# A change to a kernel

A Trainium2 kernel in raw Bass. Each change is traced through the code before it is run; then its result is given, and at the end why.

## The inputs

From the reference program:

~~~python
D_MODEL = 2048
BATCH = 1
SEQ = 256
DEPTH = 2
HEAD_DIM = 128
A_HEADS = 6
A_HALF = HEAD_DIM // 2
A_WIDTH = A_HEADS * HEAD_DIM
B_HEADS = 6
B_WIDTH = B_HEADS * HEAD_DIM
B_Q_RANK = 512
B_KV_RANK = 256
IDX_HEADS = 16
IDX_DIM = 64
TOPK_MAX = 256
C_GROUPS = 4
C_GROUP_DIM = 128
C_WIDTH = C_GROUPS * C_GROUP_DIM
CHUNK = 128
MIX_WIDTH = A_WIDTH + B_WIDTH + C_WIDTH
IN_SIZES = (A_WIDTH, A_WIDTH, A_WIDTH, B_Q_RANK, B_KV_RANK, IDX_DIM, IDX_HEADS, C_WIDTH, C_WIDTH)
IN_COLS = sum(IN_SIZES)
MEM_LEN = 256
X_HEADS = 4
X_DIM = 128
FFN_HIDDEN = ((-(-8 * D_MODEL // 3) + 255) // 256) * 256
REL_BUCKETS = 32
REL_MAX_DIST = 128
REL_HEADS = A_HEADS + B_HEADS
Q_BLOCK = 128
EPS = 1e-6
DEPTH_2 = 1
HEAD_DIM_2 = 64
N_Q_HEADS = D_MODEL // 128
N_KV_HEADS = 4
Q_PER_KV = N_Q_HEADS // N_KV_HEADS
ATTN_W = N_Q_HEADS * HEAD_DIM_2
KV_W = N_KV_HEADS * HEAD_DIM_2
WINDOW = 128
BLOCK = 128
SSM_W = D_MODEL // 2
GROUP = 16
N_GROUPS = SSM_W // GROUP
STATE = 64
NORM_EPS = 1e-6
def setup_inputs(seed=0):
    out = dict(first_inputs(seed))
    for name, value in second_inputs(seed + 1).items():
        if name != "x":
            out[name + "_2"] = value
    return out
def setup_inputs(seed=0):
    import zlib
    import numpy as np
    out = dict(_drawn_inputs(seed))
    spreads = {}
    factors = {'c_ln_g': 2.932,
     'c_ln_b': 6.368,
     'norm_w_2': 8.0,
     'q_norm_w_2': 8.0,
     'k_norm_w_2': 8.0,
     'sinks_2': 8.0,
     'A_re_2': 64.0,
     'A_im_2': 64.0,
     'log_dt_2': 64.0,
     'B_re_2': 64.0,
     'B_im_2': 64.0,
     'C_re_2': 64.0,
     'C_im_2': 64.0,
     'b_glu_2': 53.093}
    for name, (base, spread) in spreads.items():
        noise = np.random.default_rng([zlib.crc32(name.encode()), seed]).standard_normal(out[name].shape)
        drawn = base * np.exp(spread * noise) if base else spread * noise
        out[name] = __import__('jax').numpy.asarray(drawn.astype(out[name].dtype))
    for name, factor in factors.items():
        out[name] = (out[name] * factor).astype(out[name].dtype)
    return out
~~~

## The kernel

This version passes the check below. Parts that the changes do not touch are left out, as marked.

~~~python
import math
from contextlib import ExitStack
import concourse.bass as bass
import numpy as np
from concourse import mybir
F32 = mybir.dt.float32
F32R = mybir.dt.float32r
ALU = mybir.AluOpType
ACT = mybir.ActivationFunctionType
AX = mybir.AxisListType
P = 128
D = 2048
KD = D // P
T = 256
NT = T // P
L = 2
# ... lines 17 to 19 left out
FF = 5632
# ... lines 21 to 24 left out
W = 512
SLOTS = 4
# ... lines 27 to 31 left out
        self.unit, self.index = unit, index
        self.packed = name in PACKED or form == "F"
        self.ku = KU * W // width if self.packed else KU
        self.units = kchunks // self.ku
        self.parity, self.turn = index % 2, index // 2
        self.end = unit + self.units
        self.blocks = width // P
def plan(specs):
    groups, unit = {}, 0
# ... lines 41 to 45 left out
NJ = FF // W
# ... lines 47 to 70 left out
LG, LU = plan(LAYER)
# ... lines 72 to 90 left out
def woven(groups, steps):
    units = [("unit", g, n) for g in groups for n in range(g.units)]
# ... lines 93 to 97 left out
    assert not left
    return out
# ... lines 100 to 106 stand in the diff
    for name in MIXING:
        at += LG[name].units
# ... lines 109 to 155 left out
LTP = numbered(LTURNS)
NTP = len(LTP)
NCT = 8
# ... lines 159 to 206 left out
class Pos:
    def __init__(self, layer, turn=None):
        self.layer, self.turn = layer, turn
    def n(self, kind, count):
        per, step, before = COUNTS[kind] if isinstance(kind, str) else (kind, 0, 0)
        if self.layer is None:
            return count
        value = self.layer * per + (before + count)
        return value if self.turn is None or not step else self.turn * step + value
# ... lines 216 to 234 left out
def build(nc, stream, x, mem, x_cols, mem_cols, params, rows, post_g, sparams, sinks, onehot, rel, b_rows, c_pack, out,
          toep_scratch, mem_scratch, turn_scratch, map_scratch, b_scratch, u_scratch):
    ctx = ExitStack()
    with ctx:
# ... lines 239 to 241 left out
        def at_offset(name, offset, shape, dt=F32):
            return nc.alloc_sbuf_tensor_at(name, shape, dt, offset=offset)
# ... lines 244 to 256 left out
        xh, xl = xhl[:, :, 0, :], xhl[:, :, 1, :]
        y_at = place[0]
        y = sb("y", [P, NT, D])
        mixT = at_offset("mixT", y_at, [P, KD, T])
        par_at = place[0]
        par = sb("par", [P, NPC])
        row_at = place[0]
        row = sb("row", [P, NBR])
        gpost_at = place[0]
        gpost = sb("gpost", [P, D])
        bias_at = place[0]
# ... lines 268 to 280 left out
        qp_at = place[0]
# ... lines 282 to 284 left out
        r_at = place[0]
# ... lines 286 to 297 left out
        cqh = sb("cqh", [P, 4, T], F32R)
# ... lines 299 to 303 left out
        junk = at_offset("junk", r_at, [P, D])
# ... lines 305 to 311 stand in the diff
        turn_a = at_offset("turn_a", made_at, [P, 4, T])
# ... lines 313 to 316 left out
        ctmp = [at_offset(f"ctmp{n}", made_at + 4096 * n, [P, 4 * NCT, 32]) for n in range(2)]
        assert made_at + 24576 <= place[0] + 4096
        b_raw = at_offset("b_raw", made_at, [P, 8 * P])
# ... lines 320 to 337 stand in the diff
        memT = at_offset("memT", qp_at, [P, KD, T])
        xT = at_offset("xT", y_at, [P, KD, T])
        memkv = at_offset("memkv", r_at + 8192, [P, L, 2, 4 * T])
# ... lines 341 to 350 left out
        r_at = qp_at + 16384
# ... lines 352 to 397 left out
        unit_used = sem("unit_used")
        acc_read = [sem(f"acc_read{n}") for n in range(2)]
# ... lines 400 to 420 left out
        par_loaded = sem("par_loaded")
# ... lines 422 to 433 left out
        x_hi = sem("x_hi")
# ... lines 435 to 469 left out
        gated = sem("gated")
        sums_made = sem("sums_made")
        sums_high = sem("sums_high")
        sums_low = sem("sums_low")
        mixed_made = sem("mixed_made")
        mixed_high = sem("mixed_high")
        mixed_done = sem("mixed_done")
        part_copied = sem("part_copied")
        gate_sums = sem("gate_sums")
        gate_acts = sem("gate_acts")
# ... lines 480 to 513 left out
        turns_stored = [sem(f"turns_stored{n}") for n in range(2)]
# ... lines 515 to 523 left out
        ss, rs = small[:, 0:2], small[:, 2:4]
# ... lines 525 to 555 left out
        def take_turn(pe, pos, turn):
            pe.wait_ge(tp_read[turn % 2], pos.n("turn2", turn // 2 + 1))
            return tp[turn % 2]
        def see_turn(eng, pos, turn):
            eng.wait_ge(tp_full, pos.n("turn", turn + 1))
            return tp[turn % 2]
        def after_turn(eng, pos, turn):
            eng.wait_ge(tp_read[turn % 2], pos.n("turn2", turn // 2 + 2))
        def see_group(eng, pos, g):
            eng.wait_ge(unit_used, pos.n("unit", g.end + SLOTS))
            return (acc if g.form == "T" else accC)[g.parity]
        def after_units(eng, pos, j, n):
            eng.wait_ge(unit_used, pos.n("unit", LG[f"gate{j}"].unit + n + SLOTS))
        def seven_banks(j):
            g, up = LG[f"gate{j}"], LG[f"up{j}"]
            first, second = acc[g.parity], acc[up.parity]
            late, early = [tp[(LTP["h0"] + n) % 2][:, :, :].rearrange("p (a b) t -> p a (b t)", b=2) for n in range(2)]
# ... lines 573 to 582 stand in the diff
        def after_group(eng, pos, g):
            eng.wait_ge(acc_read[g.parity], pos.n("acc", g.turn + 2))
# ... lines 585 to 613 left out
        def _(sp):
# ... lines 615 to 638 left out
        def _(pe):
            def product(pos, g, a_h, a_l, only=None, quad_ready=None, unit_ready=None, also_read=None,
                        chunk_ready=None, begin=0):
                a = (acc if g.form == "T" else accC)[g.parity]
                for n in range(begin, g.units) if only is None else (only,):
# ... lines 644 to 653 left out
                    for k in range(g.ku):
# ... lines 655 to 658 left out
                        high, low = part_of(hi[s], g, k), part_of(lo[s], g, k)
# ... lines 660 to 699 left out
            def last_product(pos, g, a_h, a_l, also_read=None):
# ... lines 701 to 704 left out
                for t in range(NT):
                    for n in range(early, g.units):
# ... lines 707 to 720 left out
                        if t == NT - 1:
                            last.then_inc(unit_used, 1)
                    if t == 0:
                        last.then_inc(first_tile, 1)
            def unit_product(pos, g, n, t, a_h, a_l):
                if n == 0 and t == 0:
                    pe.wait_ge(acc_read[g.parity], pos.n("acc", g.turn + 1))
# ... lines 728 to 736 left out
                if t == NT - 1:
                    last.then_inc(unit_used, 1)
            def side_product(pos, g, n, a_h, a_l, chunk_ready=None):
# ... lines 740 to 752 left out
                last.then_inc(unit_used, 1)
            def transposes(pos, turn, blocks, begins=True, ends=True):
                o = take_turn(pe, pos, turn) if begins else tp[turn % 2]
                for c, t, src in blocks:
                    last = nc.tensor.transpose(o[:, c, t * P:(t + 1) * P], src, ident[:, :])
                if ends:
                    last.then_inc(tp_full, 1)
# ... lines 760 to 773 left out
            def stay_warm(into, src, n):
                for _ in range(n):
                    nc.tensor.matmul(acc[into][:, 0, :], src[:, 0, 0:P], src[:, 0:2, :], start=True, stop=True)
            FILL_IN = {0: (1, 0, 0), 1: (0, 3, 1), 2: (0, 0, 0)}
            def raw_start(pos, k, tag, turns, g):
                src = cqh if k else h2h
                before, between, behind = FILL_IN[k]
                a = (acc if g.form == "T" else accC)[g.parity]
                by_tile = g.form == "T"
                def tile(o, q, t, chunks=range(4)):
# ... lines 784 to 787 left out
                def quad(q):
# ... lines 789 to 804 left out
                def whole_unit(n):
# ... lines 806 to 820 left out
                    last.then_inc(unit_used, 1)
# ... lines 822 to 829 left out
                pe.wait_ge(acc_read[g.parity], pos.n("acc", g.turn + 1))
# ... lines 831 to 917 left out
            for layer in range(L):
# ... lines 919 to 1034 left out
                branch_products(pos, 0, "wo", xh, xl, lambda q: pe.wait_ge(mix_split, pos.n(4, q + 1)))
# ... lines 1036 to 1090 left out
                    x_out(1, i)
                branch_products(pos, 1, "xo", cqh, cql)
# ... lines 1093 to 1109 stand in the diff
                    nc.tensor.matmul(o, ah, b[0], start=start, stop=False)
                    nc.tensor.matmul(o, ah, b[1], start=False, stop=False)
                    return nc.tensor.matmul(o, al, b[0], start=False, stop=stop)
                def seven(pos, j, n, o, enter=None):
                    u = LG[f"gate{j}"].unit + 2 * n
                    s, m = u % SLOTS, n // 2
                    begin, end = n == 0, n == 6
# ... lines 1117 to 1131 stand in the diff
                    three(o["q6"], *mixed[2], t2, begin, end)
                    if enter is not None:
# ... lines 1134 to 1136 left out
                    if first_turn(pos, j) and n == 0:
                        eight(pos, j, 1, o, 0)
                        after_turn(pe, pos, LTP["h0"])
                        three(o["q3"], *mixed[0], b22, True, False).then_inc(unit_used, 2)
                        eight(pos, j, 1, o, 1)
                    else:
                        last.then_inc(unit_used, 1)
                        for k in range(2):
                            eight(pos, j, n + 1, o, k)
                def eight(pos, j, n, o, k):
# ... lines 1147 to 1156 left out
                    if not (first_turn(pos, j) and n == 1 and k == 0):
                        last.then_inc(unit_used, 1)
                def gate_up(pos, j):
                    g, up = LG[f"gate{j}"], LG[f"up{j}"]
                    o = seven_banks(j)
                    def enter():
                        if first_turn(pos, j):
                            across(pos, 0)
                        pe.wait_ge(acc_read[up.parity], pos.n("acc", up.turn + 1))
                    pe.wait_ge(acc_read[g.parity], pos.n("acc", g.turn + 1))
                    if first_turn(pos, j):
                        after_turn(pe, pos, LTP["fpre2"])
                        after_turn(pe, pos, LTP["fpre3"])
                    else:
# ... lines 1171 to 1202 stand in the diff
            pos = Pos(L)
# ... lines 1204 to 1303 left out
            def ahead(self, pos, g, limit=LU + SLOTS):
                while self.next < min(g.end + self.LEAD, limit):
                    self.split(pos, self.next)
                    self.next += 1
            def before(self, pos, g, n, limit):
                while self.next < min(g.unit + n + 1 + self.LEAD, limit):
                    self.split(pos, self.next)
                    self.next += 1
# ... lines 1312 to 1314 left out
        def _(act):
            def split(pos, u):
                s, (quad, part) = u % SLOTS, quad_of(pos, u)
                act.wait_ge(raw_loaded[s], pos.n("raw", 16 * (u // SLOTS + 1)))
                act.wait_ge(unit_used, pos.n("unit", u + 1))
                if part == 1:
                    act.wait_ge(sums_made, pos.n("quad", quad))
# ... lines 1322 to 1328 stand in the diff
                a = see_group(act, pos, g)
# ... lines 1330 to 1348 left out
            def across_high(pos, tag, turns, gain, g):
                for q in range(4):
# ... lines 1351 to 1355 left out
                    last.then_inc(x_hi, 1)
# ... lines 1357 to 1545 left out
            for layer in range(L):
# ... lines 1547 to 1555 left out
                for step, *at in MIX:
                    if step == "unit":
                        units.before(pos, *at, LU + SLOTS)
                    elif step == "out":
# ... lines 1560 to 1571 left out
                        if name in ("cua", "cub"):
                            halves_ = [lg[0][:, 2 * n:2 * n + 2, :] for n in range(2)]
# ... lines 1574 to 1679 left out
                def x_high(m, i):
                    act.wait_ge(x_values, pos.n(4, 2 * m + i + 1))
                    part = values_of(i)[:, 2 * m:2 * m + 2, :]
                    nc.scalar.activation(cqh[:, 2 * m:2 * m + 2, i * P:(i + 1) * P], part, ACT.Copy).then_inc(x_hi, 1)
# ... lines 1684 to 1702 left out
                def gate(pos, j):
                    g = LG[f"gate{j}"]
                    units.ahead(pos, g)
                    a = see_group(act, pos, g)
                    if j:
                        act.wait_ge(gated, pos.n("gated", j))
                    else:
                        act.wait_ge(in_roots, pos.n("norm", 3 * NT))
                    for t in range(NT):
                        last = nc.scalar.activation(sg[:, t, :], a[:, t, :], ACT.Silu, scale=rs[:, t:t + 1])
# ... lines 1713 to 1719 stand in the diff
                    after_units(act, pos, j, 14)
                    nc.scalar.activation(sg[:, 0, :], seven_banks(j)["p1"], ACT.Copy).then_inc(part_copied, 1)
                    units.ahead(pos, LG[f"up{j}"])
                    act.wait_ge(gate_sums, pos.n("seven", j))
                    for t in range(NT):
                        last = nc.scalar.activation(sg[:, t, :], sg[:, t, :], ACT.Silu, scale=rs[:, t:t + 1])
                    last.then_inc(gate_acts, 1)
# ... lines 1727 to 1752 stand in the diff
                    units.next = LG[f"down{NJ - 4}_3"].end + units.LEAD
                    for j in (NJ - 2, NJ - 1):
                        gate_up(pos, j)
                else:
                    act.dma_start(craw[:, :, :, :].rearrange("p m s w -> p (m s w)"), c_pack).then_inc(craw_loaded, 16)
                    for j in range(1, NJ):
                        c = j - 2
                        makes = 0 <= c < NCT
                        if j == NJ - 1:
                            for n in range(2):
                                act.wait_ge(turns_stored[n], 16 * (NCT // 2))
                            act.dma_start(b_raw[:, :], b_rows).then_inc(b_loaded, 16)
                        if makes:
                            if c == 0:
                                act.wait_ge(maps_made, 1)
                            for half in range(2):
                                units.before(pos, LG[f"gate{j}"], 2 * half, LU + SLOTS)
                                act.drain()
                                for b in range(2 * half, 2 * half + 2):
                                    n = 4 * c + b
                                    nc.scalar.activation(turn_a[:, b, :], iota[:, :], ACT.Copy, scale=ssm[:, 3, n:n + 1])
# ... lines 1774 to 1784 stand in the diff
                            elif c > 1:
# ... lines 1786 to 1813 stand in the diff
                                          maps[:, :, :, :].rearrange("p m s w -> p (m s w)")).then_inc(maps_stored, 16)
                squares_out(pos, 2, [LG[f"down{NJ - 1}_{n}"] for n in range(4)], added=True)
                units.new_layer()
            pos = Pos(L)
            def ahead(name):
                units.ahead(pos, SG[name], SU)
# ... lines 1820 to 1854 left out
            for step, *at in SMIX:
# ... lines 1856 to 1958 left out
                elif step == "ys_high":
                    n = at[0]
                    half = slice(4 * n, 4 * n + 4)
                    act.wait_ge(skipped, NCT - 1 + n)
# ... lines 1963 to 1989 left out
        def _(dve):
            def split(pos, u):
                s, (quad, part) = u % SLOTS, quad_of(pos, u)
                if part == 0:
# ... lines 1994 to 2013 stand in the diff
                for t in range(NT):
# ... lines 2015 to 2018 left out
                for q in range(4):
                    if q >= 2:
                        units.before(pos, g, 2 * q - 4, g.end)
                    dve.wait_ge(x_hi, pos.n("hi", HIS.get(f"{tag}{q}", q) + 1))
# ... lines 2023 to 2104 left out
            def raw_norm(pos, k, tag, turns, gain, g, add=False):
                o = tp[turns[f"{tag}0"] % 2]
                def low(c, part, high):
# ... lines 2108 to 2113 left out
                by_tile = g.form == "T"
# ... lines 2115 to 2288 left out
            for layer in range(L):
# ... lines 2290 to 2484 left out
                dve.wait_ge(unit_used, pos.n("unit", xq.unit + 6 + SLOTS))
# ... lines 2486 to 2511 left out
                def x_low(m, i):
                    dve.wait_ge(x_hi, pos.n("hi", HIS[f"xV{2 * m + i}"] + 1))
                    part = acc[xq.parity][:, i, :].rearrange("p (a b) -> p a b", b=P)[:, 2 * m:2 * m + 2, :]
                    rows_ = slice(i * P, (i + 1) * P)
                    nc.vector.tensor_tensor(cql[:, 2 * m:2 * m + 2, rows_], part,
                                            cqh[:, 2 * m:2 * m + 2, rows_].bitcast(F32), ALU.subtract).then_inc(x_split, 1)
# ... lines 2518 to 2535 left out
                raw_norm(pos, 2, "fpre", LTP, lambda c: pcol("f_pre_g", c), LG["gate0"])
# ... lines 2537 to 2543 stand in the diff
                    g = LG[f"up{j}"]
                    units.ahead(pos, g)
                    if j == 0:
                        dve.wait_ge(in_roots, pos.n("norm", 3 * NT))
# ... lines 2548 to 2572 stand in the diff
                        return halves_.rearrange("p (m c) t -> p m c t", c=4)[:, :, 0:2, :]
                    units.ahead(pos, LG["gate0"])
                    for c in range(2):
                        nc.vector.tensor_tensor(x_whole[:, :, c, :], whole(xh)[:, :, c, :].bitcast(F32),
                                                whole(xl)[:, :, c, :].bitcast(F32), ALU.add)
                    units.before(pos, LG["up0"], 0, LU + SLOTS)
                    dve.drain()
                    a11, a21 = [x_whole[:, :, 0, t * P:(t + 1) * P] for t in range(NT)]
                    a12, a22 = [x_whole[:, :, 1, t * P:(t + 1) * P] for t in range(NT)]
                    nc.vector.tensor_tensor(x_mixed[:, 3, :, :], a11, a21, ALU.subtract)
                    nc.vector.tensor_tensor(x_mixed[:, 1, :, :], a22, a21, ALU.subtract)
                    dve.drain()
                    nc.vector.tensor_tensor(x_mixed[:, 2, :, :], a22, x_mixed[:, 3, :, :], ALU.add)
                    dve.drain()
# ... lines 2587 to 2631 stand in the diff
                    with dve.Fori(1, (NJ - 1) // 2 - 1) as turn:
# ... lines 2633 to 2637 left out
                else:
# ... lines 2639 to 2654 left out
                    for j in range(1, NJ):
# ... lines 2656 to 2661 left out
                        elif c < NCT:
# ... lines 2663 to 2668 left out
                            for b, s in enumerate(range(4 * c, 4 * c + 4)):
                                nc.vector.scalar_tensor_tensor(turn_a[:, b, :], iota[:, :], ssm[:, 4, s:s + 1],
                                                               turn_a[:, b, :], ALU.mult, ALU.subtract)
                            units.before(pos, g, 5, LU + SLOTS)
# ... lines 2673 to 2687 stand in the diff
            def ahead(name):
                units.ahead(pos, SG[name], SU)
# ... lines 2690 to 2694 left out
            nc.vector.tensor_copy(rs_wide2[:, :, :], rs.unsqueeze(2).to_broadcast([P, NT, P])).then_inc(rs_spread, 1)
# ... lines 2696 to 2888 left out
            for n in range(4):
# ... lines 2890 to 2896 left out
                gate = gsv[:, :, n * W:(n + 1) * W]
# ... lines 2898 to 2900 left out
                nc.vector.tensor_tensor(part, part, gate, ALU.add).then_inc(merged_done, 1)
# ... lines 2902 to 2918 left out
        def _(pool):
# ... lines 2920 to 2933 left out
            def load_parameters(at, row_):
                pool.dma_start(par[:, :], params[at:at + P, :]).then_inc(par_loaded, 16)
                pool.dma_start(row[:, :], rows[row_:row_ + 1, :].to_broadcast([P, NBR])).then_inc(par_loaded, 16)
# ... lines 2937 to 2939 left out
            pool.dma_start(toep_scratch[row_:16 * row_].rearrange("(p w) -> p w", w=row_),
                           toep_scratch[0:row_].unsqueeze(0).to_broadcast([15, row_])).then_inc(toep_spread, 16)
# ... lines 2942 to 2946 left out
            def load_biases(first, final):
                pool.wait_ge(toep_spread, 16)
                for b in range(first, final):
                    pool.wait_ge(unit_used, MU + 5 + 3 * b + SLOTS)
                    load_bias(b)
            for layer in range(L):
                pos = Pos(layer)
                def load_gain(k):
                    if k:
# ... lines 2956 to 2961 stand in the diff
                def norm(k):
# ... lines 2963 to 3006 left out
                if layer + 1 < L:
                    pool.wait_ge(unit_used, pos.n("unit", LG[f"down{NJ - 2}_3"].end + SLOTS))
# ... lines 3009 to 3014 left out
            pool.dma_start(sink[:, :], sinks.to_broadcast([P, NQ])).then_inc(sink_loaded, 16)
# ... lines 3016 to 3039 left out
PAIRED = tuple(f"gate{j}" for j in range(1, NJ))
# ... lines 3041 to 3051 left out
def across(rows):
    return np.asarray(rows).T.reshape(KD, P, T).transpose(1, 0, 2).reshape(P, KD * T)
# ... lines 3054 to 3130 left out
def kernel(**inputs):
    from concourse import bacc
    from concourse.bass_utils import run_bass_kernel_spmd
    a = {n: np.asarray(v) for n, v in inputs.items()}
    stream = [units_of(a["x_wkv"][l][:, n].reshape(D, W), MG[f"mem_{'kv'[n]}{l}"]) for l in range(L) for n in range(2)]
# ... lines 3136 to 3144 stand in the diff
    arrays = {
# ... lines 3146 to 3173 left out
~~~

## The check

Each version is built for the chip and then run in the instruction-level simulator with its race detector on. The run must end, and the outputs must be finite and agree with the reference within bounds. A version can fail by a data race, a semaphore race, a deadlock, NaN or inf, wrong values, a read of memory that it has not written, or a refusal by the build. The simulator fills memory that was never written with NaN and refuses most reads of bytes that still belong to an earlier tile.

## Change 1, to the kernel above

~~~diff
--- before.py
+++ after.py
@@ -100,7 +100,7 @@
 QUADS = {LG[f"gate{j}"].unit + 4 * m + k: (4 * (j - 1) + m + 1, k)
          for j in range(1, NJ) for m in range(4) for k in range(2)}
 def quad_of(pos, u):
-    return QUADS.get(u, (0, None)) if pos.layer == 0 else (0, None)
+    return QUADS.get(u, (0, None)) if pos.layer in range(L) else (0, None)
 MIX_ORDER = (2, 0, 1, 3)
 def mixing_steps():
     ends, at = {}, 0
@@ -305,7 +305,7 @@
         qxT = at_offset("qxT", r_at + 8192, [P, HX, T])
         gu = at_offset("gu", r_at, [P, 2 * NT, W])
         sg = gu[:, 0:NT, :]
-        hm = [at_offset(f"hm{n}", r_at + 4096 * (2 - n), [P, NT, W]) for n in range(2)]
+        hm = at_offset("hm", r_at + 8192, [P, NT, W])
         rsb = sb("rsb", [P, T])
         rs_wide = sb("rs_wide", [P, NT, P])
         made_at = r_at + 12288
@@ -320,18 +320,22 @@
         b_half = [at_offset(f"b_half{n}", made_at + 4096 * (1 + n), [P, 8 * P], F32R) for n in range(2)]
         hTh = at_offset("hTh", qp_at, [P, 4, T], F32R)
         hTl = at_offset("hTl", qp_at + 4096, [P, 4, T], F32R)
-        h2h = at_offset("h2h", qp_at + 10240, [P, 4, T], F32R)
-        h2l = at_offset("h2l", row_at + (-row_at) % 512, [P, 4, T], F32R)
+        h2_at = par_at + (-par_at) % 512
+        h2h = at_offset("h2h", h2_at, [P, 4, T], F32R)
+        h2l = at_offset("h2l", h2_at + 4096, [P, 4, T], F32R)
+        assert h2_at + 8192 <= gpost_at
         part_u = at_offset("part_u", r_at + 8192, [P, W])
-        sums_at = r_at + 12288
-        sums = at_offset("sums", sums_at, [P, 3, W])
-        sums_h = at_offset("sums_h", sums_at + 6144, [P, 3, W], F32R)
-        sums_l = at_offset("sums_l", sums_at + 12288, [P, 3, W], F32R)
-        x_whole = at_offset("x_whole", sums_at, [P, 4, 2, T])
-        x_mixed = at_offset("x_mixed", sums_at + 8192, [P, 4, 4, P])
-        x_mixed_h = at_offset("x_mixed_h", sums_at + 18432, [P, 4, 4, P], F32R)
-        x_mixed_l = at_offset("x_mixed_l", sums_at + 26624, [P, 4, 4, P], F32R)
-        assert sums_at + 34816 <= nc.sbuf_usable_end - 64
+        free_at = r_at + 12288
+        sums_at = [(free_at, free_at + 6144, free_at + 12288), (qp_at + 8192, bias_at, bias_at + 6144)]
+        mixed_at = [(free_at + 18432, free_at + 26624), (r_at + 36864, gpost_at)]
+        assert qp_at + 14336 <= r_at and free_at + 34816 <= nc.sbuf_usable_end - 64
+        sums = [at_offset(f"sums{l}", sums_at[l][0], [P, 3, W]) for l in range(L)]
+        sums_h = [at_offset(f"sums_h{l}", sums_at[l][1], [P, 3, W], F32R) for l in range(L)]
+        sums_l = [at_offset(f"sums_l{l}", sums_at[l][2], [P, 3, W], F32R) for l in range(L)]
+        x_whole = at_offset("x_whole", y_at, [P, 4, 2, T])
+        x_mixed = at_offset("x_mixed", y_at + 8192, [P, 4, 4, P])
+        x_mixed_h = [at_offset(f"x_mixed_h{l}", mixed_at[l][0], [P, 4, 4, P], F32R) for l in range(L)]
+        x_mixed_l = [at_offset(f"x_mixed_l{l}", mixed_at[l][1], [P, 4, 4, P], F32R) for l in range(L)]
         toep = at_offset("toep", bias_at, [12, TOEP])
         oneh = at_offset("oneh", bias_at + 6144, [32, TOEP])
         relt = at_offset("relt", bias_at + 7680, [32, 12])
@@ -573,10 +577,8 @@
             return {"p1": first[:, 0, :], "q6": first[:, 1, :], "q7": second[:, 0, :], "q5": second[:, 1, :],
                     "p2": early[:, 0, :], "q4": early[:, 1, :], "q3": late[:, 0, :], "q8": late[:, 1, :],
                     "q75": second[:, :, :], "p2q4": early, "q3q8": late}
-        def hidden_halves(layer, j):
-            if layer == 0:
-                return (h2h, h2l) if j % 2 else (hTh, hTl)
-            return (h2h, h2l) if j == NJ - 1 else (hTh, hTl)
+        def hidden_halves(j):
+            return (h2h, h2l) if j % 2 else (hTh, hTl)
         def qk_part(name):
             first = 4 * int(name[2]) + 2 * "ab".index(name[3])
             return (QA if first < HA else kaT)[:, first % HA:first % HA + 2, :]
@@ -1093,17 +1095,14 @@
                 ready = raw_start(pos, 2, "fpre", LTP, LG["gate0"])
                 def across(pos, j):
                     pe.wait_ge(gated, pos.n("gated", j + 1))
-                    src = hm[j % 2] if layer else hm[0]
-                    transposes(pos, LTP[f"h{j}"], [(c, t, src[:, t, c * P:(c + 1) * P])
+                    transposes(pos, LTP[f"h{j}"], [(c, t, hm[:, t, c * P:(c + 1) * P])
                                                    for c in range(4) for t in range(NT)])
                 def down(pos, j):
                     after_turn(pe, pos, LTP[f"h{j}"])
                     for n in range(4):
-                        if n == 3 and j == NJ - 2 and layer:
-                            across(pos, NJ - 1)
-                        elif n == 2 and not layer:
+                        if n == 2:
                             across(pos, j + 1)
-                        product(pos, LG[f"down{j}_{n}"], *hidden_halves(layer, j))
+                        product(pos, LG[f"down{j}_{n}"], *hidden_halves(j))
                 def first_turn(pos, j):
                     return j == 1 and pos.turn is None
                 def three(o, ah, al, b, start, stop):
@@ -1117,15 +1116,15 @@
                     near, far = slice(0, P), slice(P, 2 * P)
                     b11, b21 = [(hi[s][:, k, :], lo[s][:, k, :]) for k in range(KU)]
                     b22, t4 = [(hi[s + 1][:, k, :], lo[s + 1][:, k, :]) for k in range(KU)]
-                    t1, t3, t2 = [(sums_h[:, k, :], sums_l[:, k, :]) for k in range(3)]
-                    mixed = [(x_mixed_h[:, k, m, :], x_mixed_l[:, k, m, :]) for k in range(4)]
+                    t1, t3, t2 = [(sums_h[layer][:, k, :], sums_l[layer][:, k, :]) for k in range(3)]
+                    mixed = [(x_mixed_h[layer][:, k, m, :], x_mixed_l[layer][:, k, m, :]) for k in range(4)]
                     pe.wait_ge(split_done, pos.n("unit", u + 1 + SLOTS))
                     three(o["p1"], xh[:, 2 * n, near], xl[:, 2 * n, near], b11, begin, end)
                     three(o["p2"], xh[:, 2 * n + 1, near], xl[:, 2 * n + 1, near], b21, begin, False).then_inc(unit_used, 1)
                     pe.wait_ge(split_done, pos.n("unit", u + 2 + SLOTS))
                     three(o["q4"], xh[:, 2 * n + 1, far], xl[:, 2 * n + 1, far], t4, begin, False)
                     if first_turn(pos, j) and n == 0:
-                        pe.wait_ge(mixed_done, 1)
+                        pe.wait_ge(mixed_done, pos.n(1, 1))
                     else:
                         three(o["q3"], *mixed[0], b22, begin, False)
                     pe.wait_ge(sums_low, pos.n("quad", 4 * (j - 1) + m + 1))
@@ -1171,32 +1170,20 @@
                         after_turn(pe, pos, LTP[f"h{j - 1}"])
                     for n in range(0, 8, 2):
                         seven(pos, j, n, o, None if n else enter)
-                def hidden(pos, j):
-                    product(pos, LG[f"gate{j}"], xh, xl)
-                    across(pos, j - 1)
-                    product(pos, LG[f"up{j}"], xh, xl)
-                    down(pos, j - 1)
                 product(pos, LG["gate0"], xh, xl, chunk_ready=ready, begin=4 // KU)
                 product(pos, LG["up0"], xh, xl)
-                if layer:
-                    with pe.Fori(0, (NJ - 1) // 2 - 1) as turn:
-                        for j in (1, 2):
-                            hidden(Pos(layer, turn), j)
-                    for j in (NJ - 2, NJ - 1):
-                        hidden(pos, j)
-                else:
+                for j in (1, 2):
+                    gate_up(pos, j)
+                    down(pos, j - 1)
+                with pe.Fori(1, (NJ - 1) // 2 - 1) as turn:
                     for j in (1, 2):
-                        gate_up(pos, j)
-                        down(pos, j - 1)
-                    with pe.Fori(1, (NJ - 1) // 2 - 1) as turn:
-                        for j in (1, 2):
-                            gate_up(Pos(layer, turn), j)
-                            down(Pos(layer, turn), j - 1)
-                    for j in (NJ - 2, NJ - 1):
-                        gate_up(pos, j)
-                        down(pos, j - 1)
+                        gate_up(Pos(layer, turn), j)
+                        down(Pos(layer, turn), j - 1)
+                for j in (NJ - 2, NJ - 1):
+                    gate_up(pos, j)
+                    down(pos, j - 1)
                 after_turn(pe, pos, LTP[f"h{NJ - 1}"])
-                halves_ = hidden_halves(layer, NJ - 1)
+                halves_ = hidden_halves(NJ - 1)
                 for n in range(3):
                     product(pos, LG[f"down{NJ - 1}_{n}"], *halves_)
                 last_product(pos, LG[f"down{NJ - 1}_3"], *halves_)
@@ -1322,7 +1309,7 @@
                 w = width_of(pos, u)
                 nc.scalar.activation(hi[s][:, :, 0:w], raw[s][:, :, 0:w], ACT.Copy).then_inc(hi_done, 1)
                 if part == 1:
-                    nc.scalar.activation(sums_h[:, :, :], sums[:, :, :], ACT.Copy).then_inc(sums_high, 1)
+                    nc.scalar.activation(sums_h[pos.layer][:, :, :], sums[pos.layer][:, :, :], ACT.Copy).then_inc(sums_high, 1)
             units = Splitter(split)
             def copy_group(pos, g, out, func=ACT.Copy):
                 units.ahead(pos, g)
@@ -1713,7 +1700,7 @@
                     last.then_inc(acc_read[g.parity], 1)
                 def across(pos, j):
                     o = see_turn(act, pos, LTP[f"h{j}"])
-                    nc.scalar.activation(hidden_halves(layer, j)[0][:, :, :], o[:, :, :], ACT.Copy).then_inc(x_hi, 1)
+                    nc.scalar.activation(hidden_halves(j)[0][:, :, :], o[:, :, :], ACT.Copy).then_inc(x_hi, 1)
                 def gate_up(pos, j):
                     units.before(pos, LG[f"gate{j}"], 13, LU + SLOTS)
                     act.wait_ge(gated, pos.n("gated", j))
@@ -1727,26 +1714,13 @@
                     units.ahead(pos, LG[f"down{j - 1}_1"])
                     across(pos, j)
                     units.ahead(pos, LG[f"down{j - 1}_3"])
-                def hidden(pos, j):
-                    gate(pos, j)
-                    across(pos, j - 1)
-                    units.ahead(pos, LG[f"up{j}"])
-                    downs(pos, j - 1)
-                def downs(pos, j):
-                    if j == NJ - 2:
-                        units.ahead(pos, LG[f"down{j}_2"])
-                        if layer == L - 1:
-                            act.wait_ge(turns_stored[1], 16 * (NCT // 2))
-                        across(pos, NJ - 1)
-                    units.ahead(pos, LG[f"down{j}_3"])
                 gate(pos, 0)
+                units.before(pos, LG["up0"], 2, LU + SLOTS)
+                act.wait_ge(mixed_made, pos.n(1, 1))
+                nc.scalar.activation(x_mixed_h[layer][:, :, :, :], x_mixed[:, :, :, :], ACT.Copy).then_inc(mixed_high, 1)
+                units.ahead(pos, LG["up0"])
+                across(pos, 0)
                 if layer < L - 1:
-                    units.before(pos, LG["up0"], 2, LU + SLOTS)
-                    act.wait_ge(mixed_made, 1)
-                    nc.scalar.activation(x_mixed_h[:, :, :, :], x_mixed[:, :, :, :], ACT.Copy).then_inc(mixed_high, 1)
-                units.ahead(pos, LG["up0"])
-                if layer < L - 1:
-                    across(pos, 0)
                     with act.Fori(0, (NJ - 1) // 2 - 1) as turn:
                         for j in (1, 2):
                             gate_up(Pos(layer, turn), j)
@@ -1774,11 +1748,9 @@
                                     last = nc.scalar.activation(turn_b[:, b, :], iota[:, :], ACT.Identity,
                                                                 scale=ssm[:, 5, n:n + 1], bias=round_)
                             last.then_inc(whole, 1)
-                        gate(pos, j)
-                        across(pos, j - 1)
                         if makes:
                             cos_, sin_ = made[c % 2][:, 0, :, :], made[c % 2][:, 1, :, :]
-                            units.before(pos, LG[f"up{j}"], 3, LU + SLOTS)
+                            units.before(pos, LG[f"gate{j}"], 8, LU + SLOTS)
                             act.wait_ge(angles, c + 1)
                             if c == 1:
                                 act.wait_ge(maps_stored, 16)
@@ -1786,28 +1758,27 @@
                                 act.wait_ge(turns_stored[c % 2], 16 * (c // 2))
                             nc.scalar.activation(sin_, turn_a[:, :, :], ACT.Sin, scale=2 * math.pi)
                             nc.scalar.activation(cos_, turn_a[:, :, :], ACT.Sin, scale=math.pi)
-                            units.before(pos, LG[f"up{j}"], 5, LU + SLOTS)
+                            units.before(pos, LG[f"gate{j}"], 9, LU + SLOTS)
                             act.drain()
                             nc.scalar.activation(cos_, cos_, ACT.Square, scale=math.sqrt(2.0))
                             act.drain()
                             nc.scalar.activation(cos_, cos_, ACT.Identity, scale=-1.0, bias=one_).then_inc(turned, 1)
-                            units.before(pos, LG[f"up{j}"], 6, LU + SLOTS)
+                            units.before(pos, LG[f"gate{j}"], 10, LU + SLOTS)
                             act.wait_ge(turned, c + 1)
                             act.dma_start(turn_scratch[c:c + 1, :, :, :].rearrange("c p m w -> (c p) (m w)"),
                                           made[c % 2][:, :, :, :].rearrange("p m j t -> p (m j t)"))\
                                .then_inc(turns_stored[c % 2], 16)
                         if j == NJ - 1:
-                            units.before(pos, LG[f"up{j}"], 3, LU + SLOTS)
+                            units.before(pos, LG[f"gate{j}"], 8, LU + SLOTS)
                             act.wait_ge(b_loaded, 16)
                             nc.scalar.activation(b_half[0][:, :], b_raw[:, :], ACT.Copy).then_inc(b_high, 1)
-                            units.before(pos, LG[f"up{j}"], 6, LU + SLOTS)
+                            units.before(pos, LG[f"gate{j}"], 11, LU + SLOTS)
                             act.wait_ge(b_high, 1)
                             act.wait_ge(b_low, 1)
                             for m in range(2):
                                 act.dma_start(b_scratch[m].rearrange("c q i w -> (c q i w)").rearrange("(p w) -> p w", p=P),
                                               b_half[m][:, :].bitcast(F32)).then_inc(b_stored, 16)
-                        units.ahead(pos, LG[f"up{j}"])
-                        downs(pos, j - 1)
+                        gate_up(pos, j)
                         if j == 1:
                             act.wait_ge(maps_made, 1)
                             act.dma_start(map_scratch.rearrange("p m s w -> p (m s w)"),
@@ -1994,20 +1965,22 @@
                     for n in range(2):
                         dve.wait_ge(raw_loaded[s + n], pos.n("raw", 16 * (u // SLOTS + 1)))
                     b = raw_pair[s // 2]
-                    if quad > 1 or pos.turn is not None:
+                    if quad > 1 or pos.layer or pos.turn is not None:
                         dve.wait_ge(sums_low, pos.n("quad", quad - 1))
-                    nc.vector.tensor_tensor(sums[:, 0:2, :], b[:, 0:3:2, :], b[:, 3:4, :].to_broadcast([P, 2, W]), ALU.add)
+                    t_ = sums[pos.layer]
+                    nc.vector.tensor_tensor(t_[:, 0:2, :], b[:, 0:3:2, :], b[:, 3:4, :].to_broadcast([P, 2, W]), ALU.add)
                     dve.drain()
-                    nc.vector.tensor_tensor(sums[:, 2, :], sums[:, 0, :], b[:, 2, :], ALU.add)
+                    nc.vector.tensor_tensor(t_[:, 2, :], t_[:, 0, :], b[:, 2, :], ALU.add)
                     dve.drain()
-                    nc.vector.tensor_tensor(b[:, 3, :], sums[:, 2, :], b[:, 1, :], ALU.add).then_inc(sums_made, 1)
+                    nc.vector.tensor_tensor(b[:, 3, :], t_[:, 2, :], b[:, 1, :], ALU.add).then_inc(sums_made, 1)
                 dve.wait_ge(hi_done, pos.n("unit", u + 1))
                 w = width_of(pos, u)
                 nc.vector.tensor_tensor(lo[s][:, :, 0:w], raw[s][:, :, 0:w], hi[s][:, :, 0:w].bitcast(F32),
                                         ALU.subtract).then_inc(split_done, 1)
                 if part == 1:
                     dve.wait_ge(sums_high, pos.n("quad", quad))
-                    nc.vector.tensor_tensor(sums_l[:, :, :], sums[:, :, :], sums_h[:, :, :].bitcast(F32),
+                    l = pos.layer
+                    nc.vector.tensor_tensor(sums_l[l][:, :, :], sums[l][:, :, :], sums_h[l][:, :, :].bitcast(F32),
                                             ALU.subtract).then_inc(sums_low, 1)
             units = Splitter(split)
             def norm(pos, k, tag, turns, gain, src, g, keep=None):
@@ -2537,7 +2510,7 @@
                 def across(pos, j):
                     dve.wait_ge(x_hi, pos.n("hi", HIS[f"h{j}"] + 1))
                     o = tp[LTP[f"h{j}"] % 2]
-                    high, low = hidden_halves(layer, j)
+                    high, low = hidden_halves(j)
                     nc.vector.tensor_tensor(low[:, :, :], o[:, :, :], high[:, :, :].bitcast(F32), ALU.subtract)\
                       .then_inc(tp_read[LTP[f"h{j}"] % 2], 1)
                 def gate(pos, j):
@@ -2548,25 +2521,21 @@
                     after_group(dve, pos, LG[f"gate{j}"])
                     a = see_group(dve, pos, g)
                     for t in range(NT):
-                        last = nc.vector.scalar_tensor_tensor(hm[j % 2][:, t, :], a[:, t, :], rs[:, t:t + 1],
+                        last = nc.vector.scalar_tensor_tensor(hm[:, t, :], a[:, t, :], rs[:, t:t + 1],
                                                               sg[:, t, :], ALU.mult, ALU.mult)
                     last.then_inc(acc_read[g.parity], 1)
                     dve.drain().then_inc(gated, 1)
                 def down(pos, j):
                     for n in range(4):
                         g = LG[f"down{j}_{n}"]
-                        if n == 3 and j == NJ - 2 and layer:
-                            across(pos, NJ - 1)
-                            units.ahead(pos, g)
-                        else:
-                            units.ahead(pos, g)
+                        units.ahead(pos, g)
                         a = see_group(dve, pos, g)
                         part = y[:, :, n * W:(n + 1) * W]
                         if j == 0 and pos.turn is None:
                             nc.vector.tensor_copy(part, a[:, :, :]).then_inc(acc_read[g.parity], 1)
                         else:
                             nc.vector.tensor_tensor(part, part, a[:, :, :], ALU.add).then_inc(acc_read[g.parity], 1)
-                        if n == 1 and not layer:
+                        if n == 1:
                             across(pos, j + 1)
                 def mix_inputs():
                     def whole(halves_):
@@ -2587,45 +2556,44 @@
                     nc.vector.tensor_tensor(x_mixed[:, 0, :, :], a12, x_mixed[:, 2, :, :], ALU.subtract)\
                       .then_inc(mixed_made, 1)
                     units.before(pos, LG["up0"], 2, LU + SLOTS)
-                    dve.wait_ge(mixed_high, 1)
-                    nc.vector.tensor_tensor(x_mixed_l[:, :, :, :], x_mixed[:, :, :, :], x_mixed_h[:, :, :, :].bitcast(F32),
-                                            ALU.subtract).then_inc(mixed_done, 1)
+                    dve.wait_ge(mixed_high, pos.n(1, 1))
+                    nc.vector.tensor_tensor(x_mixed_l[layer][:, :, :, :], x_mixed[:, :, :, :],
+                                            x_mixed_h[layer][:, :, :, :].bitcast(F32), ALU.subtract).then_inc(mixed_done, 1)
                     dve.drain()
-                if layer == 0:
-                    mix_inputs()
+                mix_inputs()
                 gate(pos, 0)
+                def gate_up(pos, j):
+                    g, up = LG[f"gate{j}"], LG[f"up{j}"]
+                    o = seven_banks(j)
+                    units.before(pos, g, 13, LU + SLOTS)
+                    dve.wait_ge(part_copied, pos.n("seven", j))
+                    after_units(dve, pos, j, 14)
+                    nc.vector.tensor_tensor(part_u[:, :], o["q6"], gu[:, 0, :], ALU.subtract)\
+                      .then_inc(acc_read[g.parity], 1)
+                    dve.drain()
+                    nc.vector.tensor_tensor(gu[:, 1:3, :], o["q75"], part_u[:, :].unsqueeze(1).to_broadcast([P, 2, W]),
+                                            ALU.subtract)
+                    dve.drain()
+                    nc.vector.tensor_tensor(gu[:, 3, :], gu[:, 2, :], o["q7"], ALU.add)\
+                      .then_inc(acc_read[up.parity], 1)
+                    units.before(pos, g, 14, LU + SLOTS)
+                    after_units(dve, pos, j, 15)
+                    nc.vector.tensor_tensor(gu[:, 0:2, :], gu[:, 0:2, :], o["p2q4"], ALU.add)
+                    dve.drain().then_inc(gate_sums, 1)
+                    units.ahead(pos, up)
+                    after_units(dve, pos, j, 16)
+                    nc.vector.tensor_tensor(gu[:, 2:4, :], o["q3q8"], gu[:, 2:4, :], ALU.subtract)
+                    dve.drain()
+                    dve.wait_ge(gate_acts, pos.n("seven", j))
+                    for t in range(NT):
+                        nc.vector.scalar_tensor_tensor(hm[:, t, :], gu[:, NT + t, :], rs[:, t:t + 1], sg[:, t, :],
+                                                       ALU.mult, ALU.mult)
+                    dve.drain().then_inc(gated, 1)
+                def hidden(pos, j):
+                    gate_up(pos, j)
+                    down(pos, j - 1)
+                across(pos, 0)
                 if layer < L - 1:
-                    def gate_up(pos, j):
-                        g, up = LG[f"gate{j}"], LG[f"up{j}"]
-                        o = seven_banks(j)
-                        units.before(pos, g, 13, LU + SLOTS)
-                        dve.wait_ge(part_copied, pos.n("seven", j))
-                        after_units(dve, pos, j, 14)
-                        nc.vector.tensor_tensor(part_u[:, :], o["q6"], gu[:, 0, :], ALU.subtract)\
-                          .then_inc(acc_read[g.parity], 1)
-                        dve.drain()
-                        nc.vector.tensor_tensor(gu[:, 1:3, :], o["q75"], part_u[:, :].unsqueeze(1).to_broadcast([P, 2, W]),
-                                                ALU.subtract)
-                        dve.drain()
-                        nc.vector.tensor_tensor(gu[:, 3, :], gu[:, 2, :], o["q7"], ALU.add)\
-                          .then_inc(acc_read[up.parity], 1)
-                        units.before(pos, g, 14, LU + SLOTS)
-                        after_units(dve, pos, j, 15)
-                        nc.vector.tensor_tensor(gu[:, 0:2, :], gu[:, 0:2, :], o["p2q4"], ALU.add)
-                        dve.drain().then_inc(gate_sums, 1)
-                        units.ahead(pos, up)
-                        after_units(dve, pos, j, 16)
-                        nc.vector.tensor_tensor(gu[:, 2:4, :], o["q3q8"], gu[:, 2:4, :], ALU.subtract)
-                        dve.drain()
-                        dve.wait_ge(gate_acts, pos.n("seven", j))
-                        for t in range(NT):
-                            nc.vector.scalar_tensor_tensor(hm[0][:, t, :], gu[:, NT + t, :], rs[:, t:t + 1], sg[:, t, :],
-                                                           ALU.mult, ALU.mult)
-                        dve.drain().then_inc(gated, 1)
-                    def hidden(pos, j):
-                        gate_up(pos, j)
-                        down(pos, j - 1)
-                    across(pos, 0)
                     for j in (1, 2):
                         hidden(pos, j)
                     units.next -= LG["gate3"].unit - LG["gate1"].unit
@@ -2673,15 +2641,12 @@
                             dve.drain()
                             nc.vector.tensor_scalar(turn_a[:, :, :], turn_a[:, :, :], HALF_IN, -HALF_IN, ALU.min, ALU.max)\
                               .then_inc(angles, 1)
-                        units.ahead(pos, g)
-                        across(pos, j - 1)
                         if j == NJ - 1:
-                            units.before(pos, LG[f"up{j}"], 4, LU + SLOTS)
+                            units.before(pos, g, 9, LU + SLOTS)
                             dve.wait_ge(b_high, 1)
                             nc.vector.tensor_tensor(b_half[1][:, :], b_raw[:, :], b_half[0][:, :].bitcast(F32), ALU.subtract)\
                               .then_inc(b_low, 1)
-                        gate(pos, j)
-                        down(pos, j - 1)
+                        hidden(pos, j)
                 branch_out(pos, 2, [LG[f"down{NJ - 1}_{n}"] for n in range(4)], add=True)
                 units.new_layer()
             pos = Pos(L)
@@ -2956,6 +2921,8 @@
                         pool.wait_ge(h_quads, pos.n(24, 8 * k + 8))
                     else:
                         pool.wait_ge(gated_c, pos.n(1, 1))
+                    if layer == L - 1 and k == 2:
+                        pool.wait_ge(unit_used, pos.n("unit", LG[f"up{NJ - 1}"].end + SLOTS))
                     at = layer * 3 + k
                     pool.dma_start(gpost[:, :], post_g[at:at + 1, :].to_broadcast([P, D]))\
                         .then_inc(gpost_loaded, 16)
@@ -3136,9 +3103,9 @@
     for l in range(L):
         blocks = layer_blocks(a, l)
         for name, g in LG.items():
-            if l == 0 and name in PAIRED:
+            if name in PAIRED:
                 stream.append(paired_units(blocks[name], blocks["up" + name[4:]], g))
-            elif l or "gate" + name[2:] not in PAIRED or name[:2] != "up":
+            elif "gate" + name[2:] not in PAIRED or name[:2] != "up":
                 stream.append((split_units if name == "xq" else units_of)(blocks[name], g))
     second = second_blocks(a)
     stream += [units_of(second[name], g) for name, g in SG.items() if g.units]
~~~

### Trace

1. The hunks in order.
- `quad_of` is live in both layers.
- `hm` becomes one tile at `r_at + 8192`.
- `h2h` and `h2l` move over `par` and `row`. `sums*` and `x_mixed_h/l` get one address per layer. `x_whole` and `x_mixed` move to `y_at`.
- `hidden_halves` goes by parity of `j`.
- PE runs `gate_up`/`down` in both layers, and `mixed_done` is awaited with `pos.n(1, 1)`.
- ACT makes mixed halves in both layers; its layer 1 work on `turn_a`, `made` and `b_half` is set between gate units, and `downs` goes.
- DVE runs `mix_inputs`, `gate_up` and `hidden` in both layers.
- Pool's layer 1 `gpost` load for k = 2 gains a wait.
- The host packs paired units for both layers.

2. Trip counts. NJ = 5632/512 = 11. PE does j = 1, 2, then turns 1, 2, 3 (j = 3..8), then 9, 10. DVE and ACT in layer 1 are unrolled over j = 1..10. Each PE pass emits down 0..9, and down 10 follows. The indices agree.

3. Host stream. `PAIRED` covers gate1..gate10. The new conditions append paired units for those and skip up1..up10, while up0 stays. PE's `seven`/`eight` use `LG` positions in both layers, so data and use match. `width_of` is left out.

4. Layer 1 quads. `4 * (j - 1) + m + 1` runs 1..40. Does quad 1 of layer 1 overwrite sums still in use? `quad > 1 or pos.layer` now waits for quad 0 of layer 1, which is the layer's base count. The `COUNTS` entries for "quad" and "seven" are left out, so their per-layer term cannot be read. The printed form `layer * per` is general, and no printed line contradicts it.

5. `mixed_made`, `mixed_high`, `mixed_done`: one increment per layer, awaited with `pos.n(1, 1)`, which is 1 in layer 0 and 2 in layer 1. One increment meets each wait.

6. SBUF in layer 0. sums0 is r+12288..18432, sums_h0 to 24576, sums_l0 to 30720, x_mixed_h0 to 38912, x_mixed_l0 to 47104. These are disjoint, with the same end as before.

7. SBUF in layer 1. hTh and hTl take qp+0..8192, and sums1 takes qp+8192..14336, below `r_at`. sums_h1 and sums_l1 take bias_at..+12288. The made region ends at r+12288+24576 = r+36864, exactly where x_mixed_h1 starts; it ends at r+45056. x_mixed_l1 takes the 8192 bytes of `gpost`. The places of `craw`, `maps` and `ssm` are left out, so an overlap there cannot be shown.

8. `x_mixed` is y+8192..16384, and `y` is 16384 bytes. Can `down(0)` overwrite it under ACT? DVE waits `mixed_high` in `mix_inputs`, after ACT's read, and its own subtraction is followed by `dve.drain()`. The first `tensor_copy` into `y` comes later on DVE. This closes.

9. `gpost` in layer 1. PE's last read of `x_mixed_l[1]` is in j = 10. Pool waits `unit_used` up to `up10.end + SLOTS` before the k = 2 DMA. The Trainium skill's PSUM page says an increment attached to an engine instruction fires on completion, so those reads are over. DVE's earlier write follows the k = 1 norm through the new x values that feed `xh` and `xl`. Whether Pool owes ACT something after this load (`maps_made` at j = 1) is in lines left out.

10. `hm`, single. PE `across(pos, 0)` reads it; DVE's next writer of those bytes is `part_u` in `gate_up(1)`, at the same address. DVE first ran `across(pos, 0)` behind `x_hi`, which ACT gives after `tp_full`, so the transposes have ended. For j = 2 the same chain runs through `down(0)`, n = 1. This closes.

11. `h2h`/`h2l` in the FFN. Odd j writes them, with `par` read last for `f_pre_g` in the fpre norm. ACT's first write is at j = 1, after `gate(0)` has consumed `xh` and `xl`, hence after the DVE gain reads. Layer 0's last use is j = 9; Pool waits for `down9_3.end` before the lines that follow, where new parameters are loaded. j = 10 uses hTh. This closes.

12. `raw_start` has `src = cqh if k else h2h`, with `FILL_IN[0] = (1, 0, 0)`. The name passes to `stay_warm`, whose product is discarded. With k = 0 it now would read 2048 bytes over `par`/`row`. Is this PE read ordered after the parameter DMA? The layer 1 load goes out after down 9. The call and the waits before it, but for the one on `acc_read`, are left out, as are waits on `par_loaded`. It is a real suspicion, neither closed nor shown to fail.

13. Deadlock in layer 1. For c = 0..7 (j = 2..9), ACT increments `whole`, splits to gate unit 8 plus LEAD, then waits `angles`. DVE needs `hi_done` only to unit 5 plus LEAD before giving `angles`. A later ACT quad split wants `sums_made`, which DVE reaches after `angles`. No cycle.

14. j = 10: ACT splits through 8, gives `b_high`, then goes on to 11. DVE splits through 9, needing `hi_done` that ACT gives after `b_high`; then it makes `b_low`, which ACT awaits only after 11. This closes, since DVE's `b_high` wait precedes nothing ACT needs first. Both `turns_stored` are still awaited at j = 10 before `b_raw`, so the removed wait on `turns_stored[1]`, for the same count, is not missed.

15. PSUM. ACT copies `p1` after unit 14, then DVE reads the banks in turn behind `part_copied` and `after_units`. `gate_sums` and `gate_acts` order the rest, with the layer's "seven" counts. PE re-enters the `acc` banks behind `acc_read`.

16. Weighing. No printed line fails. The riskiest new access is the h2 pair over the parameters: its FFN use is closed by Pool's wait on `down{NJ - 2}_3`, while the k = 0 filler read stays the main doubt and would be a data race. The forecast is a pass, with that reservation.

Verdict before the run: it passes the check (chance of passing: 60 in 100).

### Result

The version failed with a data race.

~~~text
RaceCondition: Single-core race (core 0)
READ(h2h_114) without proper synchronization with prior op WRITE(par_59) that updates par_loaded to 48, but this READ only waited on par_loaded >= 32. The prior op is SDMA packets on SWDGE queue 0 (qPoolDynamic) engines 0,1,2,3,4,5,6,7,8,9,10,11,12,13,14,15 (#16 on engine 0).
Prior Instruction I-24931 :  PL DMACopy wait:S[unit_used]>=420 out=[dt.float32@par_59_set:[[569, 128], [1, 569]]] in=[dt.float32@in_params_set+72832:[[569, 128], [1, 569]]] queue=qPoolDynamic mode=Copy oob_is_err=True cce_op=AluOpType.bypass single_packet=False ant_dge_precooked=False  update:S[par_loaded]+=16
Current Instruction I-5860 :  PE Matmult wait:S[acc_read0]>=51 out=[dt.float32@acc0_set:[[1024, 128], [1, 512]]] in=[dt.float32r@h2h_114_set:[[1024, 128], [1, 512]], dt.float32r@h2h_114_set:[[1024, 128], [1, 128]]] start_tensor_calc=True stop_tensor_calc=True tile_size=(128, 128) tile_position=(0, 0) 
~~~

## Trying a fix

Step 12 found it: the k = 0 filler of `raw_start` reads `h2h_114`, now over `par_59`, while Pool's layer 1 load raises `par_loaded` to 48 and PE has waited only for 32. The filler needs settled bytes outside the parameters; `hTh` keeps the old `qp_at` region.

~~~diff
--- before.py
+++ after.py
@@ -779,5 +779,5 @@
             FILL_IN = {0: (1, 0, 0), 1: (0, 3, 1), 2: (0, 0, 0)}
             def raw_start(pos, k, tag, turns, g):
-                src = cqh if k else h2h
+                src = cqh if k else hTh
                 before, between, behind = FILL_IN[k]
                 a = (acc if g.form == "T" else accC)[g.parity]
~~~

The filler no longer touches `par`. In layer 0 `hTh` lies on `memT`, as the old `h2h` did; before layer 1 it holds j = 10's halves, which PE has already read in `down`. Mixing writes to that region likely follow this group's products. No count or space changes. Layer 1's new FFN, with gaps in the printed places and counts, may still hide a second fault, which keeps the chance moderate. Chance of passing: 66 in 100.

The patched version passed the check.

The run confirms that the patched version passes, with `par` no longer read by the filler; it was not run on a chip. The filler does not get back its old bytes: the old `h2h` began at `qp_at + 10240`, `hTh` begins at `qp_at`; both lie inside `memT`. The forecast's order of mixing writes rests on left-out lines. The patch cures the fault, adds no wait and gives up no part of the change.

## Why change 1 failed

The rule is the message's: a read that is not ordered before a DMA into its bytes must be ordered after that DMA's completion, for instance by a wait for its full count, its own or through another engine's. The Trainium skill's DMA page likewise makes only the full increment show landed data. Before the change `h2h` stood at `qp_at + 10240`, apart from `par`, so the filler needed no such wait. Likely only the checker objects: the filler changes no parameter, and its product appears to be thrown away. The matmul that would overwrite it is not printed, and no chip run shows it.

The trace in hindsight. Step 12 found the read, then left it "neither closed nor shown to fail", and step 16 passed the kernel with "No printed line fails". That leaned on some unseen wait to cover the layer 1 load. No printed line gives such a wait: the load is released by `unit_used`, which PE itself raises before it finishes the layer and which says nothing of the load's completion, and the visible filler has no wait of its own.

Step 11's "This closes" covers the FFN accesses before the reload, not a PE read after it. Step 12 also stated that the product "is discarded" without a line that shows it.

To carry over. When a buffer is moved onto bytes that a DMA writes, list every access by its name, fillers with unused results included, and find for each what orders it before the DMA or after the DMA's full completion count, directly or through another engine. A wait that holds the DMA behind earlier reads does not order the later ones.
